# A change to a kernel

A Trainium2 kernel in Tile. Each change is traced through the code before it is run; then its result is given, and at the end why.

## The inputs

From the reference program:

~~~python
D_MODEL = 1024
BATCH = 1
SEQ = 512
DEPTH = 2
EPS = 1e-6
D_FF = 2816
CONV_WIDTH = 4
D_RG = D_MODEL // 2
RG_BLOCKS = 8
RG_C = 8.0
ML_HEADS = 4
D_ML = D_MODEL // 2
ML_HEAD_DIM = D_ML // ML_HEADS
ML_CHUNK = 128
D_AB_IN = 2 * D_RG + 4 * D_ML + 2 * ML_HEADS
NSA_HEADS = 16
NSA_GROUPS = 4
NSA_HEAD_DIM = 64
NSA_KV = NSA_GROUPS * NSA_HEAD_DIM
NSA_WIDTH = NSA_HEADS * NSA_HEAD_DIM
CMP_BLOCK = 32
CMP_STRIDE = 16
CMP_HIDDEN = 256
SEL_BLOCK = 64
SEL_TOPN = 8
WINDOW = 256
NSA_QBLOCK = 64
NSA_BRANCHES = 3
D_NSA_IN = NSA_WIDTH + 6 * NSA_KV + NSA_BRANCHES * NSA_HEADS
FORCED_SCORE = 1e6
N_EVEN = (DEPTH + 1) // 2
N_ODD = DEPTH // 2
kernel_name = "hybrid_rglru_mlstm_nsa_macaron"
~~~

The reference program's inputs, by name, type and shape:

~~~text
x: float32 [1, 512, 1024]
ffn1_norm: float32 [2, 1024]
ffn1_w_gu: float32 [2, 1024, 5632]
ffn1_w_down: float32 [2, 2816, 1024]
mix_norm: float32 [2, 1024]
ffn2_norm: float32 [2, 1024]
ffn2_w_gu: float32 [2, 1024, 5632]
ffn2_w_down: float32 [2, 2816, 1024]
ab_w_in: float32 [1, 1024, 3080]
rg_conv_w: float32 [1, 4, 512]
rg_conv_b: float32 [1, 512]
rg_w_r: float32 [1, 8, 64, 64]
rg_b_r: float32 [1, 512]
rg_w_i: float32 [1, 8, 64, 64]
rg_b_i: float32 [1, 512]
rg_lambda: float32 [1, 512]
ml_conv_w: float32 [1, 4, 1024]
ml_conv_b: float32 [1, 1024]
ml_b_i: float32 [1, 4]
ml_b_f: float32 [1, 4]
ml_norm: float32 [1, 512]
ab_w_out: float32 [1, 1024, 1024]
nsa_w_in: float32 [1, 1024, 2608]
nsa_pe_k: float32 [1, 32, 64]
nsa_k_w1: float32 [1, 2048, 256]
nsa_k_b1: float32 [1, 256]
nsa_k_w2: float32 [1, 256, 64]
nsa_pe_v: float32 [1, 32, 64]
nsa_v_w1: float32 [1, 2048, 256]
nsa_v_b1: float32 [1, 256]
nsa_v_w2: float32 [1, 256, 64]
nsa_b_gate: float32 [1, 48]
nsa_w_out: float32 [1, 1024, 1024]
final_norm: float32 [1024]
~~~

## The kernel

This version passes the check below. Parts that the changes do not touch are left out, as marked.

~~~python
import math
from contextlib import ExitStack
import concourse.bass as bass
import concourse.tile as tile
from concourse import mybir
F32 = mybir.dt.float32
F32R = mybir.dt.float32r
AF = mybir.ActivationFunctionType
OP = mybir.AluOpType
P = 128
T = 512
NT = T // P
D = 1024
KT = D // P
DFF = 2816
JT = DFF // P
EPS = 1e-6
BIG = 1e30
CW = 1024
BW = 4 * 516
RAWB = 2
AHEAD = 60
PSB = 4
NCMP = 31
PRM = {}
def _prm_columns():
    n = 0
    for name, w in (
        ("ffn1_norm0", 8), ("ffn1_norm1", 8), ("mix_norm0", 8), ("mix_norm1", 8),
        ("ffn2_norm0", 8), ("ffn2_norm1", 8), ("final_norm", 8),
        ("rg_conv_w", 16), ("rg_conv_b", 4), ("rg_b_r", 4), ("rg_b_i", 4), ("rg_lambda", 4),
        ("ml_conv_w", 32), ("ml_conv_b", 8), ("ml_norm", 4), ("ml_b_i", 1), ("ml_b_f", 1),
        ("k_b1", 2), ("v_b1", 2), ("pe_k", 16), ("pe_v", 16), ("b_gate", 1),
    ):
        PRM[name] = n
        n += w
    return n
NPRM = _prm_columns()
def build(tc, a, out, stages=("f0a", "ab", "f0b", "f1a", "nsa", "f1b")):
    nc = tc.nc
    with ExitStack() as ctx:
        cp = ctx.enter_context(tc.tile_pool(name="cp", bufs=1))
        bp = ctx.enter_context(tc.tile_pool(name="bp", bufs=1))
        wp = ctx.enter_context(tc.tile_pool(name="wp", bufs=3))
        tp = ctx.enter_context(tc.tile_pool(name="tp", bufs=2))
        pp = ctx.enter_context(tc.tile_pool(name="pp", bufs=8, space=bass.MemoryType.PSUM))
        X = [cp.tile([P, T], F32, name=f"X{i}", tag=f"X{i}") for i in range(KT)]
        prm = cp.tile([P, NPRM], F32, name="prm")
        ones = cp.tile([P, 2], F32, name="ones")
        ident = cp.tile([P, P], F32, name="ident")
        acc = cp.tile([P, T], F32, name="acc")
        R = cp.tile([P, T], F32, name="R")
        Rcol = cp.tile([P, NT], F32, name="Rcol")
        def blk(i, dt, name):
            return bp.tile([P, BW], dt, name=name, tag=f"b{i}")
        def slots(blocks, dt, name):
            return [t[:, s * T:(s + 1) * T] for t in (blk(b, dt, f"{name}{b}") for b in blocks) for s in range(4)]
        def col(name, i=0, rows=P):
            c = PRM[name] + i
            return prm[:rows, c:c + 1]
        def psum():
            return pp.tile([P, T], F32, name="ps", bufs=PSB)
        def psum3():
            return pp.tile([P, T], F32, name="pf", bufs=1)
        def psum2():
            return pp.tile([P, T], F32, name="pt", bufs=7 - PSB)
        nc.sync.dma_start(prm, a["prm"])
        nc.vector.memset(ones, 1.0)
        nc.gpsimd.memset(ident, 0.0)
        nc.gpsimd.affine_select(out=ident, in_=ident, compare_op=OP.not_equal, fill=1.0,
                                base=0, pattern=[[-1, P]], channel_multiplier=1)
        def operand(b):
            x = slots((b, b + 1, b + 2, b + 3), F32R, "x")
            return x[:8], x[8:]
        def prep(i, g, x, sq=True):
            gc = col(g, i)
            xh, xl = x[0][i], x[1][i]
            nc.scalar.activation(xh, X[i], AF.Copy, scale=gc)
            nc.vector.scalar_tensor_tensor(xl, X[i], gc, xh.bitcast(F32), op0=OP.mult, op1=OP.subtract)
            if sq:
                square(i)
        def square(i):
            if i == 0:
                nc.scalar.activation(acc, X[i], AF.Square)
            else:
                sq = tp.tile([P, T], F32, name="t2", bufs=3)
                nc.scalar.activation(sq, X[i], AF.Square)
                nc.gpsimd.tensor_add(acc, acc, sq)
        def rsqrt(dst, ms):
            t = tp.tile([P, 16], F32, name="rt")[:, :ms.shape[1]]
            nc.scalar.activation(t, ms, AF.Sqrt)
            nc.vector.reciprocal(dst, t)
            nc.vector.tensor_mul(t, dst, dst)
            nc.vector.tensor_mul(t, t, ms)
            nc.vector.tensor_scalar(t, t, -0.5, 1.5, op0=OP.mult, op1=OP.add)
            nc.vector.tensor_mul(dst, dst, t)
        def rms():
            ps = psum()
            for t in range(NT):
                nc.tensor.matmul(ps[:, 2 * t:2 * t + 2], acc[:, t * P:(t + 1) * P], ones, start=True, stop=True)
            ms = tp.tile([P, NT], F32, name="ms")
            nc.vector.tensor_scalar(ms, ps[:, 0:2 * NT:2], 1.0 / D, EPS, op0=OP.mult, op1=OP.add)
            rsqrt(Rcol, ms)
            ps = psum()
            for t in range(NT):
                nc.tensor.matmul(ps[:, t * P:(t + 1) * P], Rcol[:, t:t + 1].to_broadcast([P, P]), ident,
                                 start=True, stop=True)
            nc.scalar.activation(R, ps, AF.Copy)
        def wraw(src, n=CW):
            raw = wp.tile([P, CW], F32, name="raw", bufs=RAWB)
            nc.sync.dma_start(raw[:, :n], src)
            return raw
        def wload(src, n=CW, eng=None):
            with tc.high_priority(offset=AHEAD):
                raw = wraw(src, n)
                hi = wp.tile([P, CW], F32R, name="whi")
                lo = wp.tile([P, CW], F32R, name="wlo")
                nc.scalar.activation(hi[:, :n], raw[:, :n], AF.Copy)
                (eng or nc.vector).tensor_sub(lo[:, :n], raw[:, :n], hi[:, :n].bitcast(F32))
            return hi, lo
        def mm3(ps, wh, wl, xh, xl, start, stop):
            nc.tensor.matmul(ps, wh, xh, start=start, stop=False)
            nc.tensor.matmul(ps, wh, xl, start=False, stop=False)
            nc.tensor.matmul(ps, wl, xh, start=False, stop=stop)
        def proj(src, x, eng=None, ps=None):
            hi, lo = wload(src, eng=eng)
            ps = ps or psum()
            for k in range(KT):
                mm3(ps, hi[:, k * P:(k + 1) * P], lo[:, k * P:(k + 1) * P], x[0][k], x[1][k],
                    k == 0, k == KT - 1)
            return ps
        early = {}
        def ahead(x, name, ids):
            for i in ids:
                early[name, i] = proj(a[name][i], x)
            rms()
        def fm(x, name, i, eng=None, ps=None):
            return early.pop((name, i), None) or proj(a[name][i], x, eng, ps)
        def proj_tok(src, x):
            pss = [psum() for _ in range(NT)]
            for c in range(KT // 2):
                hi, lo = wload(src[c])
                for kk in range(2):
                    k = 2 * c + kk
                    wh, wl = hi[:, kk * T:(kk + 1) * T], lo[:, kk * T:(kk + 1) * T]
                    for t in range(NT):
                        xh = x[0][k][:, t * P:(t + 1) * P]
                        xl = x[1][k][:, t * P:(t + 1) * P]
                        nc.tensor.matmul(pss[t], xh, wh, start=k == 0, stop=False)
                        nc.tensor.matmul(pss[t], xl, wh, start=False, stop=False)
                        nc.tensor.matmul(pss[t], xh, wl, start=False, stop=k == KT - 1)
            return pss
        def ffn(wgu, wd, x, hb, nxt):
            hs = slots(hb, F32R, "h")
            HH, HL = hs[0::2], hs[1::2]
            for j in range(JT):
                gh, gl = wload(wgu[j, 0])
                uh, ul = wload(wgu[j, 1])
                pg, pu = psum(), psum2()
                seq = [(k, w) for k in range(KT) for w in range(2)]
                if j:
                    seq.sort(key=lambda e: e[1])
                for k, w in seq:
                    ks = slice(k * P, (k + 1) * P)
                    ps, hi, lo = ((pg, gh, gl), (pu, uh, ul))[w]
                    mm3(ps, hi[:, ks], lo[:, ks], x[0][k], x[1][k], k == 0, k == KT - 1)
                if j == 0:
                    rms()
                t1 = tp.tile([P, T], F32, name="t1", bufs=3)
                t2 = tp.tile([P, T], F32, name="t2", bufs=3)
# ... lines 171 to 174 left out
                hh, hl = HH[j], HL[j]
                nc.scalar.activation(hh, t2, AF.Copy)
                nc.vector.tensor_sub(hl, t2, hh.bitcast(F32))
            for i in range(KT):
                ps = psum()
                for c0 in range(0, JT, 8):
                    n = min(8, JT - c0)
                    hi, lo = wload(wd[i, :, c0 * P:(c0 + n) * P], n * P)
                    for k in range(n):
                        kk = c0 + k
                        mm3(ps, hi[:, k * P:(k + 1) * P], lo[:, k * P:(k + 1) * P], HH[kk], HL[kk],
                            kk == 0, kk == JT - 1)
                nc.vector.scalar_tensor_tensor(X[i], ps, 0.5, X[i], op0=OP.mult, op1=OP.add)
                nxt(i)
        def out_proj(w, yh, yl, nxt, lead):
            for i0, n in ((0, lead), *((i, 1) for i in range(lead, KT))):
                ts = [(i, *wload(w[i]), psum()) for i in range(i0, i0 + n)]
                for half in range(2):
                    for _, hi, lo, ps in ts:
                        for k in range(4 * half, 4 * half + 4):
                            mm3(ps, hi[:, k * P:(k + 1) * P], lo[:, k * P:(k + 1) * P], yh[k], yl[k],
                                k == 0, k == KT - 1)
                for i, _, _, ps in ts:
                    nc.vector.tensor_add(X[i], ps, X[i])
                    nxt(i)
        def ab(x, nxt):
            NH = 4
# ... lines 202 to 208 left out
            EP, KQ = slots((15,), F32, "ep"), slots((16,), F32, "kq")
# ... lines 210 to 212 left out
            C = misc[:, :NH * 129].rearrange("p (h e) -> p h e", h=NH)
            h4 = lambda s: s.rearrange("p (h t) -> p h t", h=NH)
            mask = cp.tile([P, P], F32, name="mlmask")
# ... lines 216 to 219 left out
            sp = cp.tile([P, 4], F32, name="sp")
            w1 = cp.tile([P, 4], F32, name="spw1")
            w2 = cp.tile([P, 4], F32, name="spw2")
            w3 = cp.tile([P, 4], F32, name="spw3")
# ... lines 224 to 237 left out
            nc.vector.tensor_scalar(sp, w3, 4.0, None, op0=OP.mult)
            def conv(ps, w, i, n, b, dst, y):
                nc.vector.tensor_mul(y, ps, R)
                nc.scalar.activation(dst, y, AF.Identity, scale=col(w, 3 * n + i), bias=col(b, i))
                for s in range(1, 4):
                    nc.vector.scalar_tensor_tensor(dst[:, s:], y[:, :T - s], col(w, (3 - s) * n + i), dst[:, s:],
                                                   op0=OP.mult, op1=OP.add)
            wg = NUM.rearrange("p c h e -> p (c h e)")[:, :8 * P]
            nc.sync.dma_start(wg, a["rg_gates"])
            def rg_conv(i):
                ps = fm(x, "ab_fm", i)
                y = tp.tile([P, T], F32, name="t2", bufs=3)
                conv(ps, "rg_conv_w", i, 4, "rg_conv_b", rg[i % 2][0], y)
            def rg_scan(i):
                y = tp.tile([P, T], F32, name="t2", bufs=3)
# ... lines 253 to 266 left out
            M, LI, Z, E_ = (misc[q:q + 4, 516:516 + T] for q in (0, 32, 64, 96))
            G, LF, Bc = (misc[q:q + 4, 516 + T:516 + 2 * T] for q in (0, 32, 64))
            EM = misc[0:4, 516 + 2 * T:516 + 3 * T]
            O4 = ones[0:4, 0:1].to_broadcast([4, T])
            gcol = cp.tile([P, NT, 8], F32, name="gcol")
# ... lines 272 to 290 left out
            def gate_cols():
                ps = psum2()
                for c in range(NT):
                    cs = slice(c * P, (c + 1) * P)
                    nc.tensor.transpose(ps[:, c * 8:c * 8 + 4], G[:, cs], ident[:4, :4])
                    nc.tensor.transpose(ps[:, c * 8 + 4:c * 8 + 8], EM[:, cs], ident[:4, :4])
                nc.vector.tensor_copy(gcol, ps[:, :NT * 8])
            def qk(i):
                ps = fm(x, "ab_fm", 5 + i, nc.gpsimd)
                y = tp.tile([P, T], F32, name="t2", bufs=3)
                dst = qT[:, i] if i < 4 else kT[:, i - 4]
                conv(ps, "ml_conv_w", i, 8, "ml_conv_b", dst, y)
                nc.scalar.activation(dst, dst, AF.Silu)
            def out_gate(i):
                ps = fm(x, "ab_fm", 13 + i, nc.gpsimd)
                z = tp.tile([P, T], F32, name="t1", bufs=3)
                nc.vector.tensor_mul(z, ps, R)
                nc.scalar.activation(z, z, AF.Sigmoid)
                nc.vector.tensor_scalar(sig_o[:, i], z, col("ml_norm", i), None, op0=OP.mult)
            def rg_out(i):
                ps = fm(x, "ab_fm", 17 + i, nc.gpsimd)
                z = tp.tile([P, T], F32, name="t1", bufs=3)
                nc.vector.tensor_mul(z, ps, R)
                nc.scalar.activation(z, z, AF.Gelu_apprx_tanh)
                nc.vector.tensor_mul(z, z, hs[i])
                nc.scalar.activation(yah[i], z, AF.Copy)
                nc.vector.tensor_sub(yal[i], z, yah[i].bitcast(F32))
# ... lines 318 to 331 left out
            SC = 128 ** -0.5
            mlast = None
            for c in range(NT):
# ... lines 335 to 342 left out
                mlast = tp.tile([P, NH], F32, name="mlast")
                nc.vector.tensor_copy(mlast, h4(pm)[:, :, P - 1])
                if c:
                    Dt = h4(tp.tile([P, T], F32, name="t2", bufs=3))
# ... lines 347 to 375 left out
            YB = [blk(b, F32R, n)[:, :4 * T].rearrange("p (h t) -> p h t", h=NH) for b, n in ((6, "ybh"), (7, "ybl"))]
            n16 = lambda name: cp.tile([P, NT, NH], F32, name=name)
# ... lines 378 to 392 left out
            for c in range(NT):
# ... lines 394 to 398 left out
                z = h4(tp.tile([P, T], F32, name="t2", bufs=3))
# ... lines 400 to 404 left out
        def nsa(x, nxt):
# ... lines 406 to 408 left out
            KH = slots((4,), F32R, "kh")
            b5, b6, b7 = (blk(b, F32R, f"k{b}") for b in (5, 6, 7))
            KL = [b5[:, m * T:(m + 1) * T] for m in range(2)]
            VC = b5[:, 2 * T:3 * T].rearrange("p (g e) -> p g e", g=NG)
            kw = [t[:, n * 576:(n + 1) * 576] for t in (b6, b7) for n in range(3)]
            KWH, KWL = kw[0:4], kw[4:6]
            V = [t[:, n * 1024:(n + 1) * 1024].rearrange("p (b g e) -> p b g e", b=2, g=NG)
                 for t in (blk(b, F32R, f"v{b}") for b in (8, 9)) for n in range(2)]
            PB = [blk(b, F32, f"pb{b}") for b in (14, 15, 16)]
            TT = [t[:, :5 * 256].rearrange("p (g t) -> p g t", g=5) for t in PB[:2]]
            HID = PB[2][:, 0:4 * 124]
# ... lines 420 to 422 left out
            MC = PB[1][:, 1792:1920].rearrange("p (t n) -> p t n", t=NT)
            PC = [t.rearrange("p (r n) -> p r n", r=2)
                  for t in (PB[1][:, 1920:1984], PB[1][:, 1984:2048], PB[2][:, 1792:1856], PB[2][:, 1856:1920])]
            MS = cp.tile([P, T], F32, name="MS")
            MW = cp.tile([P, 3 * P], F32, name="MW")
            valid0 = cp.tile([P, 2], F32, name="valid0")
# ... lines 429 to 434 left out
            nc.gpsimd.affine_select(out=MW[:, 2 * P:], in_=MW[:, 2 * P:], compare_op=OP.is_ge, fill=BIG,
                                    base=0, pattern=[[-1, P]], channel_multiplier=1)
            nc.gpsimd.memset(MC, 0.0)
            nc.gpsimd.affine_select(out=MC, in_=MC, compare_op=OP.is_ge, fill=BIG,
                                    base=-31, pattern=[[P, NT], [-16, 32]], channel_multiplier=1)
            nc.gpsimd.memset(valid0, 1.0)
            nc.gpsimd.affine_select(out=valid0, in_=valid0, compare_op=OP.is_ge, fill=0.0,
                                    base=-31, pattern=[[0, 2]], channel_multiplier=1)
            nc.sync.dma_start(w2, a["cmp_w2"])
            def cmp_in(kv, m):
                tt = TT[kv]
                ps = fm(x, "nsa_fm", 2 * kv + m)
                for gg in range(2):
                    g, rr = 2 * m + gg, half[gg]
                    nc.vector.tensor_mul(tt[top, g], ps[rr, 0::2], R[rr, 0::2])
                    nc.vector.tensor_mul(tt[bot, g], ps[rr, 1::2], R[rr, 1::2])
            hid = {}
            def cmp_hidden(kv, w1, pe, b1):
                tt = TT[kv]
                nc.gpsimd.memset(tt[:, 4], 0.0)
                nc.gpsimd.tensor_copy(tt[:, 4, 0:16], prm[:, PRM[pe]:PRM[pe] + 16])
                p2 = [psum2(), psum2()]
                for c in range(4):
                    w = wraw(a[w1][c])
                    for q in range(4):
                        n = 4 * c + q
                        for m in range(2):
                            nc.tensor.matmul(p2[m][:, :155].rearrange("p (g n) -> p g n", g=5),
                                             w[:, q * 256 + m * P:q * 256 + (m + 1) * P],
                                             tt[:, :, n:n + 8 * 30 + 1:8], start=n == 0, stop=n == 15)
                    yield
                hid[kv] = []
                for m in range(2):
                    bb = tp.tile([P, 1], F32, name="cb")
                    nc.vector.tensor_add(bb, p2[m][:, 124:125], col(b1, m))
                    ht = HID[:, (2 * kv + m) * 124:(2 * kv + m + 1) * 124]
                    nc.scalar.activation(ht, p2[m][:, :124], AF.Gelu_apprx_tanh, bias=bb)
                    hid[kv].append(ht)
                yield
            def cmp_keys(hid):
                for K in kw:
                    for c0 in (31, 575):
                        nc.scalar.activation(K[:, c0:c0 + 1], MS[:, 0:1], AF.Copy)
                ps = psum2()
                for m in range(2):
                    nc.tensor.matmul(ps[:, :124], w2[:, m * P:(m + 1) * P], hid[m], start=m == 0, stop=m == 1)
                for g in range(NG):
                    rr = half[g % 2]
                    kc = ps[:, g * NCMP:(g + 1) * NCMP]
                    for c0 in (0, 544):
                        d = slice(c0, c0 + NCMP)
                        nc.scalar.activation(KWH[g][:, d], kc, AF.Copy)
                        nc.vector.tensor_sub(KWL[g // 2][rr, d], kc[rr], KWH[g][rr, d].bitcast(F32))
            def cmp_values(hid):
                nc.scalar.activation(VC[0:32], MS[0:32].rearrange("p (g e) -> p g e", g=NG), AF.Copy, scale=0.0)
                ps = psum2()
                for g in range(NG):
                    for m in range(2):
                        nc.tensor.matmul(ps[:NCMP, g * H2:(g + 1) * H2], hid[m][:, g * NCMP:(g + 1) * NCMP],
                                         w2[:, 2 * P + m * H2:2 * P + (m + 1) * H2], start=m == 0, stop=m == 1)
                vc = ps[:NCMP, :256].rearrange("p (g e) -> p g e", g=NG)
                nc.scalar.activation(VC[:NCMP, :, 0:H2], vc, AF.Copy)
                nc.vector.tensor_sub(VC[:NCMP, :, H2:P], vc, VC[:NCMP, :, 0:H2].bitcast(F32))
            def keys(br, m):
                ps = fm(x, "nsa_fm", 4 + 2 * br + m, nc.gpsimd if m else None, psum3() if m else None)
                y = tp.tile([P, T], F32, name="t1", bufs=3)
                nc.vector.tensor_mul(y, ps, R)
                kl = KL[m] if br == 0 else KWL[m][:, 32:544]
                for gg in range(2):
                    g, own, oth = 2 * m + gg, half[gg], half[1 - gg]
                    kh = KH[g] if br == 0 else KWH[g][:, 32:544]
                    nc.scalar.activation(kh[own], y[own], AF.Copy)
                    nc.scalar.activation(kh[oth], y[own], AF.Copy)
                    nc.vector.tensor_sub(kl[own], y[own], kh[own].bitcast(F32))
            def values():
                pss = proj_tok(a["nsa_v"], x)
                for t in range(NT):
                    pv = pss[t].rearrange("p (b g e) -> p b g e", b=2, g=NG)
                    nc.scalar.activation(V[t][:, :, :, 0:H2], pv, AF.Copy, scale=Rcol[:, t:t + 1])
                    nc.vector.scalar_tensor_tensor(V[t][:, :, :, H2:P], pv, Rcol[:, t:t + 1],
                                                   V[t][:, :, :, 0:H2].bitcast(F32), op0=OP.mult, op1=OP.subtract)
            def gates():
                ps = proj(a["nsa_fm"][8], x)
                gz = tp.tile([P, T], F32, name="t1", bufs=3)
                nc.vector.tensor_mul(gz[:48], ps[:48], R[:48])
                nc.scalar.activation(gz[:48], gz[:48], AF.Sigmoid, bias=col("b_gate", rows=48))
                ps = psum2()
                for t in range(NT):
                    nc.tensor.transpose(ps[:, t * 48:(t + 1) * 48], gz[:48, t * P:(t + 1) * P], ident[:48, :48])
                nc.vector.tensor_copy(gate, ps[:, :NT * 48].rearrange("p (t c) -> p t c", t=NT))
            QH = {}
            def queries(m):
                g = m // 2
                if m % 2 == 0:
                    QH[g] = slots((10 + g % 2,), F32R, "q")
                ps = fm(x, "nsa_fm", 9 + m, nc.gpsimd if m > 1 else None, psum3())
                y = tp.tile([P, T], F32, name="t1", bufs=3)
                nc.vector.scalar_tensor_tensor(y, ps, -0.125, R, op0=OP.mult, op1=OP.mult)
                for par in range(2):
                    q = QH[g][2 * (m % 2) + par]
                    own, oth = half[par], half[1 - par]
                    nc.scalar.activation(q[own], y[own], AF.Copy)
                    if par == g % 2:
                        nc.vector.tensor_sub(q[oth], y[own], q[own].bitcast(F32))
                    else:
                        nc.scalar.activation(q[oth], y[own], AF.Copy)
                        nc.vector.tensor_sub(q[own], y[own], q[own].bitcast(F32))
            OB = {}
            cnt = [0, 0, 0]
            def room(n):
                b, at = cnt[1], cnt[2]
                if at + n > ring[b].shape[1]:
                    b, at = (b + 1) % len(ring), 0
                cnt[1:] = b, at + n
                return ring[b][:, at:at + n]
            def attend(g, qb, par):
                qs = slice(qb * P, (qb + 1) * P)
                rr = half[g % 2]
                nk = (qb + 1) * P
                nw = min(3, qb + 1) * P
                w0, wwin, wcmp = (160, 0, 384) if qb == 3 else (0, 32, 0)
                n1, n2 = max(256, nk), max(256, nw + 32)
                mx = tp.tile([P, 2, 3], F32, name="mx", bufs=4)
                sm = tp.tile([P, 2, 3], F32, name="sm", bufs=4)
                cf = tp.tile([P, 2, 3], F32, name="cf", bufs=4)
                pc = PC[cnt[0] % len(PC)]
                pt = []
                for r in range(2):
                    q = QH[g][2 * r + par]
                    Pb = room(nk + nw)
                    p1, p2 = psum(), psum()
                    nc.tensor.matmul(p1[:, :n1], q[:, qs], KH[g][:, :n1], start=True, stop=False)
                    nc.tensor.matmul(p1[:, :n1], q[rr, qs], KL[g // 2][rr, :n1], start=False, stop=True)
                    nc.tensor.matmul(p2[:, :n2], q[:, qs], KWH[g][:, w0:w0 + n2], start=True, stop=False)
                    nc.tensor.matmul(p2[:, :n2], q[rr, qs], KWL[g // 2][rr, w0:w0 + n2], start=False, stop=True)
                    pslc, pw = Pb[:, 0:nk], Pb[:, nk:nk + nw]
                    for b, dst, src, msk in ((0, pc[:, r], p2[:, wcmp:wcmp + 32], MC[:, qb]),
                                             (1, pslc, p1[:, :nk], MS[:, T - nk:]),
                                             (2, pw, p2[:, wwin:wwin + nw], MW[:, 3 * P - nw:])):
                        nc.vector.tensor_tensor_reduce(out=dst, in0=src, in1=msk, scale=1.0, scalar=3e38,
                                                       op0=OP.add, op1=OP.min, accum_out=mx[:, r, b:b + 1])
                        nc.scalar.activation(dst, dst, AF.Exp, scale=-1.0, bias=mx[:, r, b:b + 1],
                                             accum_out=sm[:, r, b:b + 1])
                    pt.append((pc[:, r], pslc, pw))
                cnt[0] += 1
                gt = gate[:, qb, 12 * g:12 * g + 12].rearrange("p (r s b) -> p r s b", s=2, b=3)[:, :, par]
                nc.vector.reciprocal(cf, sm)
                nc.vector.tensor_mul(cf, cf, gt)
                if qb == 0:
                    nc.vector.tensor_mul(cf[:, :, 0], cf[:, :, 0], valid0)
                for b in (1, 2):
                    for r in range(2):
                        w = pt[r][b].shape[1]
                        nc.gpsimd.tensor_mul(pt[r][b], pt[r][b], cf[:, r, b:b + 1].to_broadcast([P, w]))
                nc.gpsimd.tensor_mul(pc, pc, cf[:, :, 0:1].to_broadcast([P, 2, 32]))
                po = psum2()
                kb0 = max(0, qb - 2)
                blocks = [(1, V[k][:, 0, g], k * P) for k in range(qb + 1)]
                blocks += [(2, V[k][:, 1, g], (k - kb0) * P) for k in range(kb0, qb + 1)]
                pairs = [blocks[n:n + 2] for n in range(0, len(blocks), 2)] + [[(0, VC[0:32, g], 0)]]
                for n, pair in enumerate(pairs):
                    kk = 32 if pair[0][0] == 0 else P
                    w = len(pair) * 2 * P
                    px = psum2()
                    for m, (b, _, off) in enumerate(pair):
                        for r in range(2):
                            nc.tensor.transpose(px[:kk, (2 * m + r) * P:(2 * m + r + 1) * P],
                                                pt[r][b][:, off:off + kk], ident)
                    ph = tp.tile([P, T], F32, name="t1", bufs=3).bitcast(F32R)
                    pl = tp.tile([P, T], F32, name="t2", bufs=3).bitcast(F32R)
                    nc.scalar.activation(ph[:kk, :w], px[:kk, :w], AF.Copy)
                    nc.vector.tensor_sub(pl[:kk, :w], px[:kk, :w], ph[:kk, :w].bitcast(F32))
                    for m, (_, v, _) in enumerate(pair):
                        ms = slice(m * 2 * P, (m + 1) * 2 * P)
                        nc.tensor.matmul(po[:, :2 * P], v, ph[:kk, ms], start=n == 0 and m == 0, stop=False)
                        nc.tensor.matmul(po[:, :2 * P], v, pl[:kk, ms], start=False,
                                         stop=n == len(pairs) - 1 and m == len(pair) - 1)
                if g not in OB:
                    OB[g] = blk((12, 13, 0, 1)[g], F32R, f"o{g}")[:, :4 * T].rearrange("p (k t) -> p k t", k=4)
                o = tp.tile([P, T], F32, name="t2", bufs=3)[:H2, :2 * P]
                nc.scalar.activation(o, po[H2:, :2 * P], AF.Copy)
                nc.vector.tensor_add(o, po[:H2, :2 * P], o)
                oh, ol = OB[g][half[par], 0:2, qs], OB[g][half[par], 2:4, qs]
                o = o.rearrange("p (k t) -> p k t", k=2)
                nc.vector.tensor_copy(oh, o)
                nc.vector.tensor_sub(ol, o, oh.bitcast(F32))
            def out_half(m, nxt):
                for i in range(KT):
                    hi, lo = wload(a["nsa_out"][i][:, m * 4 * P:(m + 1) * 4 * P], 4 * P)
                    ps = psum() if m else psum3()
                    for k in range(4):
                        ob = OB[2 * m + k // 2]
                        mm3(ps, hi[:, k * P:(k + 1) * P], lo[:, k * P:(k + 1) * P], ob[:, k % 2], ob[:, 2 + k % 2],
                            k == 0, k == 3)
                    nc.vector.tensor_add(X[i], ps, X[i])
                    if nxt:
                        nxt(i)
            ahead(x, "nsa_fm", (0, 1, 2))
            for kv in range(2):
                for m in range(2):
                    cmp_in(kv, m)
            hk, hv = cmp_hidden(0, "k_w1", "pe_k", "k_b1"), cmp_hidden(1, "v_w1", "pe_v", "v_b1")
            for f in (lambda: keys(0, 0), lambda: keys(1, 0), values, lambda: queries(0)):
                next(hk)
                f()
            next(hk)
            for f in (lambda: cmp_keys(hid[0]), lambda: queries(1), gates):
                next(hv)
                f()
            next(hv)
            next(hv)
            cmp_values(hid[1])
            fill = {0: [lambda: queries(2), lambda: queries(3), lambda: keys(0, 1), lambda: keys(1, 1)],
                    1: [lambda: queries(4), lambda: queries(5), lambda: queries(6), lambda: queries(7)],
                    2: [], 3: [lambda: out_half(0, None)]}
            ring += [wp.tile([P, CW], F32, name="seg", tag=t) for t in ("whi", "wlo")]
            for g in range(NG):
                if g == 2:
                    ring[3:] = []
                    cnt[1:] = 0, 0
                    ring += [blk(b, F32, f"pb{b}")[:, 0:1792] for b in (2, 3)]
                for qb in range(NT):
                    for par in range(2):
                        attend(g, qb, par)
                for f in fill[g]:
                    f()
            out_half(1, nxt)
        plan = {"f0a": "ffn1_norm0", "ab": "mix_norm0", "f0b": "ffn2_norm0",
                "f1a": "ffn1_norm1", "nsa": "mix_norm1", "f1b": "ffn2_norm1"}
        stages = list(stages)
        base = 0
        x = operand(base)
        for i in range(KT):
            nc.sync.dma_start(X[i], a["xT"][:, i])
            prep(i, plan[stages[0]], x, False)
        for i in range(KT):
            square(i)
        for n, st in enumerate(stages):
            nbase = 4 if st == "nsa" else base
            xn = []
            def nxt(i, n=n, nbase=nbase, xn=xn):
                if n + 1 == len(stages):
                    square(i)
                else:
                    if not xn:
                        xn.append(operand(nbase))
                    prep(i, plan[stages[n + 1]], xn[0])
            if st == "ab":
                ab(x, nxt)
            elif st == "nsa":
                nsa(x, nxt)
            else:
                f = {"f0a": 0, "f0b": 1, "f1a": 2, "f1b": 3}[st]
                hb = list(range(4, 15)) if base == 0 else list(range(4)) + list(range(8, 15))
                ffn(a["wgu"][f], a["wd"][f], x, hb, nxt)
            base = nbase
            x = xn[0] if xn else None
        rms()
        for i in range(KT):
            y = tp.tile([P, T], F32, name="t1", bufs=3)
            nc.vector.scalar_tensor_tensor(y, X[i], col("final_norm", i), R, op0=OP.mult, op1=OP.mult)
            nc.sync.dma_start(out[:, i], y)
def layout(inputs):
# ... lines 698 to 700 left out
    r = {}
    r["xT"] = v["x"][0].T.reshape(KT, P, T).transpose(1, 0, 2)
    def mtiles(w):
        k, m = w.shape
        return w.reshape(k // P, P, m // P, P).transpose(2, 1, 0, 3).reshape(m // P, P, k)
    def padded(w):
        z = np.zeros((w.shape[0], P), f)
        z[:, :w.shape[1]] = w
        return z
    gus, wds = [], []
    for n in range(2):
        for nm in ("ffn1", "ffn2"):
            gus.append(mtiles(v[nm + "_w_gu"][n]).reshape(2, JT, P, D).transpose(1, 0, 2, 3))
            wds.append(mtiles(v[nm + "_w_down"][n]))
    r["wgu"], r["wd"] = np.stack(gus), np.stack(wds)
    w = v["ab_w_in"][0]
# ... lines 717 to 719 left out
    r["ab_fm"] = np.concatenate([mtiles(w[:, 0:512]), mtiles(wif), mtiles(w[:, 1024:2048]),
                                 mtiles(w[:, 2560:3072]), mtiles(w[:, 512:1024])])
    tok = lambda w: w.reshape(4, 2, P, T).transpose(0, 2, 1, 3).reshape(4, P, 2 * T)
    r["ab_v"] = tok(w[:, 2048:2560])
    r["ab_out"] = mtiles(v["ab_w_out"][0])
# ... lines 725 to 731 left out
    r["nsa_fm"] = np.concatenate([mtiles(w[:, 1024:1280]), mtiles(w[:, 1280:1536]), mtiles(w[:, 1536:1792]),
                                  mtiles(w[:, 2048:2304]), mtiles(padded(w[:, 2560:2608])), mtiles(w[:, 0:1024])])
# ... lines 734 to 741 left out
    def put(name, cols):
        cols = np.asarray(cols)
        prm[:cols.shape[0], PRM[name]:PRM[name] + cols.shape[1]] = cols
# ... lines 745 to 761 left out
def kernel(**inputs):
# ... lines 763 to 767 left out
    aps = {n: nc.dram_tensor(n, x.shape, mybir.dt.from_np(x.dtype), kind="ExternalInput").ap()
           for n, x in arrays.items()}
    out = nc.dram_tensor("out_0_dram", (P, KT, T), F32, kind="ExternalOutput").ap()
# ... lines 771 to 775 left out
~~~

## The check

Each version is built for the chip and then run in the instruction-level simulator with its race detector on. The run must end, and the outputs must be finite and agree with the reference within bounds. A version can fail by a data race, a semaphore race, a deadlock, NaN or inf, wrong values, a read of memory that it has not written, or a refusal by the build. The simulator fills memory that was never written with NaN and refuses most reads of bytes that still belong to an earlier tile. Tile gives a tile its slot at its first write; tiles of one tag take their slots in the order in which the code first writes them, while other ready work may be reordered; a deadlock over slots is found when the kernel is built. The race detector takes semaphore waits and drains, with what follows from them, as order. Queue order serves between TensorE's matmuls and transposes, except in the row-tile case below; on another engine it does not order a compute instruction's write after an earlier compute instruction's read, whatever the distance. It also counts as data races, when nothing orders them, two engines on one PSUM bank and 32-partition quadrant, reads included; two matmuls from different row tiles of one tiling mode into one bank and quadrant; and two Pool instructions in which different Q7 cores both read or both write the same 16 partitions, the cores being counted from each operand's start partition. A wait on an engine's compute instruction covers its earlier compute instructions. Most reads of SBUF or PSUM bytes last written under another tensor's name are refused, padding included.

## Change 1, to the kernel above

~~~diff
--- before.py
+++ after.py
@@ -20,7 +20,7 @@
 BW = 4 * 516
 RAWB = 2
 AHEAD = 60
-PSB = 4
+PSB = 5
 NCMP = 31
 PRM = {}
 def _prm_columns():
@@ -61,9 +61,9 @@
         def psum():
             return pp.tile([P, T], F32, name="ps", bufs=PSB)
         def psum3():
-            return pp.tile([P, T], F32, name="pf", bufs=1)
+            return pp.tile([P, T], F32, name="ps", bufs=PSB)
         def psum2():
-            return pp.tile([P, T], F32, name="pt", bufs=7 - PSB)
+            return pp.tile([P, T], F32, name="pt", bufs=8 - PSB)
         nc.sync.dma_start(prm, a["prm"])
         nc.vector.memset(ones, 1.0)
         nc.gpsimd.memset(ident, 0.0)
@@ -134,6 +134,16 @@
             for i in ids:
                 early[name, i] = proj(a[name][i], x)
             rms()
+        def proj_steps(src, x, eng, done):
+            hi, lo = wload(src, eng=eng)
+            ps = psum()
+            for k in range(KT):
+                mm3(ps, hi[:, k * P:(k + 1) * P], lo[:, k * P:(k + 1) * P], x[0][k], x[1][k],
+                    k == 0, k == KT - 1)
+                if k < KT - 1:
+                    yield
+            done(ps)
+            yield
         def fm(x, name, i, eng=None, ps=None):
             return early.pop((name, i), None) or proj(a[name][i], x, eng, ps)
         def proj_tok(src, x):
@@ -495,8 +505,8 @@
                 vc = ps[:NCMP, :256].rearrange("p (g e) -> p g e", g=NG)
                 nc.scalar.activation(VC[:NCMP, :, 0:H2], vc, AF.Copy)
                 nc.vector.tensor_sub(VC[:NCMP, :, H2:P], vc, VC[:NCMP, :, 0:H2].bitcast(F32))
-            def keys(br, m):
-                ps = fm(x, "nsa_fm", 4 + 2 * br + m, nc.gpsimd if m else None, psum3() if m else None)
+            def keys(br, m, ps=None):
+                ps = ps or proj(a["nsa_fm"][4 + 2 * br + m], x)
                 y = tp.tile([P, T], F32, name="t1", bufs=3)
                 nc.vector.tensor_mul(y, ps, R)
                 kl = KL[m] if br == 0 else KWL[m][:, 32:544]
@@ -523,11 +533,11 @@
                     nc.tensor.transpose(ps[:, t * 48:(t + 1) * 48], gz[:48, t * P:(t + 1) * P], ident[:48, :48])
                 nc.vector.tensor_copy(gate, ps[:, :NT * 48].rearrange("p (t c) -> p t c", t=NT))
             QH = {}
-            def queries(m):
+            def queries(m, ps=None):
+                ps = ps or proj(a["nsa_fm"][9 + m], x)
                 g = m // 2
                 if m % 2 == 0:
                     QH[g] = slots((10 + g % 2,), F32R, "q")
-                ps = fm(x, "nsa_fm", 9 + m, nc.gpsimd if m > 1 else None, psum3())
                 y = tp.tile([P, T], F32, name="t1", bufs=3)
                 nc.vector.scalar_tensor_tensor(y, ps, -0.125, R, op0=OP.mult, op1=OP.mult)
                 for par in range(2):
@@ -540,14 +550,21 @@
                         nc.scalar.activation(q[oth], y[own], AF.Copy)
                         nc.vector.tensor_sub(q[own], y[own], q[own].bitcast(F32))
             OB = {}
-            cnt = [0, 0, 0]
-            def room(n):
-                b, at = cnt[1], cnt[2]
-                if at + n > ring[b].shape[1]:
-                    b, at = (b + 1) % len(ring), 0
-                cnt[1:] = b, at + n
-                return ring[b][:, at:at + n]
-            def attend(g, qb, par):
+            cnt = [0]
+            live = {}
+            def room(u, n):
+                for b in sorted(range(len(ring)), key=lambda b: -sum(l[0] == b for l in live.values())):
+                    at = 0
+                    for lo, hi in sorted(l[1:] for l in live.values() if l[0] == b):
+                        if at + n <= lo:
+                            break
+                        at = max(at, hi)
+                    if at + n <= 1792:
+                        live[u] = (b, at, at + n)
+                        return ring[b][:, at:at + n]
+                raise ValueError("no room")
+            def scores(u):
+                g, qb, par = u
                 qs = slice(qb * P, (qb + 1) * P)
                 rr = half[g % 2]
                 nk = (qb + 1) * P
@@ -558,28 +575,31 @@
                 sm = tp.tile([P, 2, 3], F32, name="sm", bufs=4)
                 cf = tp.tile([P, 2, 3], F32, name="cf", bufs=4)
                 pc = PC[cnt[0] % len(PC)]
+                cnt[0] += 1
                 pt = []
+                Pu = room(u, 2 * (nk + nw))
                 for r in range(2):
                     q = QH[g][2 * r + par]
-                    Pb = room(nk + nw)
+                    Pb = Pu[:, r * (nk + nw):(r + 1) * (nk + nw)]
                     p1, p2 = psum(), psum()
                     nc.tensor.matmul(p1[:, :n1], q[:, qs], KH[g][:, :n1], start=True, stop=False)
                     nc.tensor.matmul(p1[:, :n1], q[rr, qs], KL[g // 2][rr, :n1], start=False, stop=True)
                     nc.tensor.matmul(p2[:, :n2], q[:, qs], KWH[g][:, w0:w0 + n2], start=True, stop=False)
                     nc.tensor.matmul(p2[:, :n2], q[rr, qs], KWL[g // 2][rr, w0:w0 + n2], start=False, stop=True)
                     pslc, pw = Pb[:, 0:nk], Pb[:, nk:nk + nw]
-                    for b, dst, src, msk in ((0, pc[:, r], p2[:, wcmp:wcmp + 32], MC[:, qb]),
-                                             (1, pslc, p1[:, :nk], MS[:, T - nk:]),
-                                             (2, pw, p2[:, wwin:wwin + nw], MW[:, 3 * P - nw:])):
+                    for b, dst, src, msk in ((1, pslc, p1[:, :nk], MS[:, T - nk:]),
+                                             (2, pw, p2[:, wwin:wwin + nw], MW[:, 3 * P - nw:]),
+                                             (0, pc[:, r], p2[:, wcmp:wcmp + 32], MC[:, qb])):
                         nc.vector.tensor_tensor_reduce(out=dst, in0=src, in1=msk, scale=1.0, scalar=3e38,
                                                        op0=OP.add, op1=OP.min, accum_out=mx[:, r, b:b + 1])
                         nc.scalar.activation(dst, dst, AF.Exp, scale=-1.0, bias=mx[:, r, b:b + 1],
                                              accum_out=sm[:, r, b:b + 1])
                     pt.append((pc[:, r], pslc, pw))
-                cnt[0] += 1
-                gt = gate[:, qb, 12 * g:12 * g + 12].rearrange("p (r s b) -> p r s b", s=2, b=3)[:, :, par]
+                    if r == 0:
+                        yield
                 nc.vector.reciprocal(cf, sm)
-                nc.vector.tensor_mul(cf, cf, gt)
+                nc.vector.tensor_mul(cf, cf, gate[:, qb, 12 * g:12 * g + 12]
+                                     .rearrange("p (r s b) -> p r s b", s=2, b=3)[:, :, par])
                 if qb == 0:
                     nc.vector.tensor_mul(cf[:, :, 0], cf[:, :, 0], valid0)
                 for b in (1, 2):
@@ -587,12 +607,18 @@
                         w = pt[r][b].shape[1]
                         nc.gpsimd.tensor_mul(pt[r][b], pt[r][b], cf[:, r, b:b + 1].to_broadcast([P, w]))
                 nc.gpsimd.tensor_mul(pc, pc, cf[:, :, 0:1].to_broadcast([P, 2, 32]))
-                po = psum2()
+                probs[u] = pt
+                yield
+            def outputs(u):
+                g, qb, par = u
+                qs = slice(qb * P, (qb + 1) * P)
+                pt = probs.pop(u)
                 kb0 = max(0, qb - 2)
                 blocks = [(1, V[k][:, 0, g], k * P) for k in range(qb + 1)]
                 blocks += [(2, V[k][:, 1, g], (k - kb0) * P) for k in range(kb0, qb + 1)]
                 pairs = [blocks[n:n + 2] for n in range(0, len(blocks), 2)] + [[(0, VC[0:32, g], 0)]]
-                for n, pair in enumerate(pairs):
+                parts = []
+                def turn(pair):
                     kk = 32 if pair[0][0] == 0 else P
                     w = len(pair) * 2 * P
                     px = psum2()
@@ -604,35 +630,48 @@
                     pl = tp.tile([P, T], F32, name="t2", bufs=3).bitcast(F32R)
                     nc.scalar.activation(ph[:kk, :w], px[:kk, :w], AF.Copy)
                     nc.vector.tensor_sub(pl[:kk, :w], px[:kk, :w], ph[:kk, :w].bitcast(F32))
-                    for m, (_, v, _) in enumerate(pair):
+                    parts.append((kk, ph, pl))
+                po = []
+                def add(n):
+                    kk, ph, pl = parts[n]
+                    for m, (_, v, _) in enumerate(pairs[n]):
                         ms = slice(m * 2 * P, (m + 1) * 2 * P)
-                        nc.tensor.matmul(po[:, :2 * P], v, ph[:kk, ms], start=n == 0 and m == 0, stop=False)
-                        nc.tensor.matmul(po[:, :2 * P], v, pl[:kk, ms], start=False,
-                                         stop=n == len(pairs) - 1 and m == len(pair) - 1)
+                        nc.tensor.matmul(po[0][:, :2 * P], v, ph[:kk, ms], start=n == 0 and m == 0, stop=False)
+                        nc.tensor.matmul(po[0][:, :2 * P], v, pl[:kk, ms], start=False,
+                                         stop=n == len(pairs) - 1 and m == len(pairs[n]) - 1)
+                for n, pair in enumerate(pairs):
+                    turn(pair)
+                    yield
+                    if n == 0:
+                        po.append(psum2())
+                    else:
+                        add(n - 1)
+                        yield
+                live.pop(u)
+                add(len(pairs) - 1)
                 if g not in OB:
                     OB[g] = blk((12, 13, 0, 1)[g], F32R, f"o{g}")[:, :4 * T].rearrange("p (k t) -> p k t", k=4)
                 o = tp.tile([P, T], F32, name="t2", bufs=3)[:H2, :2 * P]
-                nc.scalar.activation(o, po[H2:, :2 * P], AF.Copy)
-                nc.vector.tensor_add(o, po[:H2, :2 * P], o)
+                nc.scalar.activation(o, po[0][H2:, :2 * P], AF.Copy)
+                nc.vector.tensor_add(o, po[0][:H2, :2 * P], o)
                 oh, ol = OB[g][half[par], 0:2, qs], OB[g][half[par], 2:4, qs]
                 o = o.rearrange("p (k t) -> p k t", k=2)
                 nc.vector.tensor_copy(oh, o)
                 nc.vector.tensor_sub(ol, o, oh.bitcast(F32))
-            def out_half(m, nxt):
+                yield
+            probs = {}
+            def out_half(m, nxt, ps=psum):
                 for i in range(KT):
                     hi, lo = wload(a["nsa_out"][i][:, m * 4 * P:(m + 1) * 4 * P], 4 * P)
-                    ps = psum() if m else psum3()
+                    acc_ = ps()
                     for k in range(4):
                         ob = OB[2 * m + k // 2]
-                        mm3(ps, hi[:, k * P:(k + 1) * P], lo[:, k * P:(k + 1) * P], ob[:, k % 2], ob[:, 2 + k % 2],
+                        mm3(acc_, hi[:, k * P:(k + 1) * P], lo[:, k * P:(k + 1) * P], ob[:, k % 2], ob[:, 2 + k % 2],
                             k == 0, k == 3)
-                    nc.vector.tensor_add(X[i], ps, X[i])
+                        yield
+                    nc.vector.tensor_add(X[i], acc_, X[i])
                     if nxt:
                         nxt(i)
-            ahead(x, "nsa_fm", (0, 1, 2))
-            for kv in range(2):
-                for m in range(2):
-                    cmp_in(kv, m)
             hk, hv = cmp_hidden(0, "k_w1", "pe_k", "k_b1"), cmp_hidden(1, "v_w1", "pe_v", "v_b1")
             for f in (lambda: keys(0, 0), lambda: keys(1, 0), values, lambda: queries(0)):
                 next(hk)
@@ -644,21 +683,52 @@
             next(hv)
             next(hv)
             cmp_values(hid[1])
-            fill = {0: [lambda: queries(2), lambda: queries(3), lambda: keys(0, 1), lambda: keys(1, 1)],
-                    1: [lambda: queries(4), lambda: queries(5), lambda: queries(6), lambda: queries(7)],
-                    2: [], 3: [lambda: out_half(0, None)]}
-            ring += [wp.tile([P, CW], F32, name="seg", tag=t) for t in ("whi", "wlo")]
-            for g in range(NG):
-                if g == 2:
-                    ring[3:] = []
-                    cnt[1:] = 0, 0
-                    ring += [blk(b, F32, f"pb{b}")[:, 0:1792] for b in (2, 3)]
-                for qb in range(NT):
-                    for par in range(2):
-                        attend(g, qb, par)
-                for f in fill[g]:
-                    f()
-            out_half(1, nxt)
+            def fillers():
+                for f, n, m in ((queries, 11, 2), (queries, 12, 3), (keys, 5, (0, 1)), (keys, 7, (1, 1)),
+                                (queries, 13, 4), (queries, 14, 5), (queries, 15, 6), (queries, 16, 7)):
+                    m = m if isinstance(m, tuple) else (m,)
+                    yield from proj_steps(a["nsa_fm"][n], x, nc.gpsimd, lambda ps, f=f, m=m: f(*m, ps))
+            units = [(g, qb, par) for g in range(NG) for qb in range(NT) for par in range(2)]
+            work, more = fillers(), out_half(0, None)
+            left = [64, 32]
+            def fill(n):
+                for _ in range(n):
+                    if left[0]:
+                        left[0] -= 1
+                        next(work)
+                    elif left[1] and stage[0] >= 2:
+                        left[1] -= 1
+                        next(more)
+            stage = [0]
+            LEAD = 2
+            with tc.manual_schedule(engines={mybir.EngineType.PE}):
+                for u in units[:LEAD]:
+                    for _ in scores(u):
+                        fill(2)
+                for n, u in enumerate(units):
+                    stage[0] = u[0]
+                    if n == 16:
+                        assert not left[0]
+                        ring += [blk(b, F32, f"pb{b}")[:, 0:1792] for b in (2, 3)]
+                    sc = scores(units[n + LEAD]) if n + LEAD < len(units) else iter(())
+                    ou = outputs(u)
+                    quota = -(-left[0] // (15 - n)) if left[0] else -(-left[1] // (32 - n))
+                    pieces = 2 * (u[1] + 1) + 2
+                    done = 0
+                    for k, _ in enumerate(ou):
+                        if k in (0, 2):
+                            next(sc, None)
+                        want = min(quota, -(-quota * (k + 1) // pieces))
+                        fill(want - done)
+                        done = max(done, want)
+                    for _ in sc:
+                        pass
+                    fill(quota - done)
+                fill(100)
+            for _ in more:
+                pass
+            for _ in out_half(1, nxt):
+                pass
         plan = {"f0a": "ffn1_norm0", "ab": "mix_norm0", "f0b": "ffn2_norm0",
                 "f1a": "ffn1_norm1", "nsa": "mix_norm1", "f1b": "ffn2_norm1"}
         stages = list(stages)
~~~

### Trace

1. Hunks in order.
- PSB goes 4 to 5. Tag `ps` gets 5 banks; `psum3` moves from tag `pf` to `ps`; `pt` gets 8-5 = 3.
- `proj_steps` is added: a stepped projection on `wload` and one `ps` bank.
- `keys` and `queries` take an optional `ps`, else call `proj`; `fm` is no longer used in them.
- `room` becomes an allocator over `ring` with a `live` table; `attend` splits into the generators `scores` and `outputs`, and the branch order becomes 1, 2, 0.
- `out_half` becomes a generator with `acc_ = ps()`.
- The lines `ahead(x, "nsa_fm", (0, 1, 2))` and the double loop over `cmp_in(kv, m)` are deleted.
- The driver becomes `fillers`, `fill` and an interleaved loop under `tc.manual_schedule`; the `seg` tiles on `whi`/`wlo` go away.

2. PSUM total: 5 + 3 = 8 banks, with no `pf`. Before, 4 + 1 + 3 = 8. The pool fits. `values` takes four `ps` at once, within five. `cmp_hidden` holds two `pt` in `p2` while `gates` or `cmp_keys` takes one: three of three, unchanged.

3. `room`: is there always space? A unit takes 2*(nk+nw): qb 0 gives 512, qb 1 gives 1024, qb 2 gives 2*(384+384) = 1536, qb 3 gives 2*(512+384) = 1792. `scores(units[n + LEAD])` claims at k = 0 of `outputs(u)`, when n and n+1 are live. Two units occupy at most two ring entries, so with three entries a third is always empty and 1792 fits. The initial `ring` is in a left-out line; the old `ring[3:] = []` shows three base entries. For those entries the `raise` is not met.

4. Filler counts. The lead consumes 2 units * 2 yields * 2 = 8 of 64 steps, leaving 56. n = 0: ceil(56/15) = 4. n = 6: 32 left, ceil(32/9) = 4. n = 13: 4 left, ceil(4/2) = 2. n = 14: 2. At n = 15 `left[0]` is 0, so there is no division by zero, and `assert not left[0]` at n = 16 holds. The `fillers` generator yields 8 per projection (7 plus the one after `done`), 8 projections, 64. `out_half(0)` yields 32, matching `left[1]`.

5. Are `QH` and `KH` ready for each unit? g = 1 is first scored at n = 6, when 32 steps are done; queries 2 and 3 end at step 16. g = 2 is first scored at n = 14, with at least 60 done; queries 4 and 5 end at step 48 and the second keys at 32. g = 3 is scored from n = 22. All are written before they are read in code order.

6. Can the slot of block 11 deadlock? `queries(6)` makes `QH[3]` on b11 at step 56, during n = 11, while units 14 and 15 still read `QH[1]` later, at n = 12 and 13. The first write of `QH[3]` must wait for those matmuls. What does that hold up? Only `y` on tag `t1` (one of three); the `ps` bank is freed once `y` is made. The outputs in between need two `ph`: `turn(n)` takes a slot freed by `add(n-2)`, which is earlier in TensorE order. `QH[3]` is not read by TensorE before n = 22. There is no cycle. Block 10 is easier: `QH[2]` comes at step 40 (n = 7), and the last reader of `QH[0]`, unit 7, is scored at n = 5.

7. `pt` inside `outputs`: `px0`, then `po`, then `px1`, `px2`. Each `px` is freed by the activation and subtraction of its own `turn`, neither of which needs a later TensorE instruction, apart from the `ph`/`pl` slots counted in step 6. `ps`: one filler bank is held, four are left for `p1`, `p2` pairs, which are drained by VectorE. This closes on the printed order.

8. Now the deleted lines. Who writes `TT` for g = 0..3? The writers are in `cmp_in`: `nc.vector.tensor_mul(tt[top, g], ps[rr, 0::2], R[rr, 0::2])` and its `bot` partner. `cmp_in` is a nested function, and its only printed call was in the deleted loop. Does the new driver call it elsewhere? `fillers` lists only `queries` and `keys`, with weight tiles 11, 12, 5, 7, 13 to 16; the lead-in list holds keys(0,0), keys(1,0), `values`, queries(0), `cmp_keys`, queries(1), `gates`. Tiles 0 to 3 of `nsa_fm` are projected nowhere. The left-out lines 406-408, 420-422 and 429-434 stand before the `def cmp_in`, so they cannot call it.

9. Who reads `TT`? `cmp_hidden(0, ...)` runs at the first `next(hk)`. It writes `nc.gpsimd.memset(tt[:, 4], 0.0)` and copies 16 columns of `prm` into `tt[:, 4, 0:16]`, so only columns 1024..1279 of `TT[0]` are written. Then the first matmul takes `tt[:, :, n:n + 8 * 30 + 1:8]`, with n = 0: all five g, 31 columns each, that is columns 0, 8, ..., 240 of each 256. For g = 0..3 these are columns 0..1023 of `pb14`, unwritten.

10. What lies there? `PB[0]` is block 14. In f1a base is 0, so `hb = list(range(4, 15))` includes 14: 11 blocks of 4 slots give 44 = 2*22 slots, all used by `HH` and `HL`. So the bytes were last written under the name `h14`. Does the slot exist for the read at build? Yes: the memset of `tt[:, 4]` is a first write of `pb14`, so Tile places the tile and nothing printed stops the build. The read in the simulator then hits bytes that belong to an earlier tile and is refused. `TT[1]` on block 15 (`ep` earlier) would meet the same at `next(hv)`.

11. Second consequence of the deletion: `ahead` ended in `rms()`, so `R` and `Rcol` for this stage are no longer made. `R` still holds the value of the f1a stage, written under its own name, so reading it is legal but wrong; `keys`, `values` and `queries` would all be scaled wrongly. This would give finite wrong values, but only in a run that gets to the end.

12. New operands: `po[0][H2:, ...]` and the others are renamings of the old ones. How `tc.manual_schedule` takes this driver is left open; nothing printed shows it refusing.

13. Weighing. The unwritten `TT` columns are read on every schedule by the first compression matmul, early in the nsa stage, before attention. Wrong `R` shows only at the final comparison. The remaining risk is a build refusal or a slot cycle under manual scheduling, for which no cycle was found. The forecast is a refused read of memory still holding another tile's data.

Verdict before the run: it reads memory that it has not written, or goes out of bounds (chance of passing: 2 in 100).

### Result

The version read memory that it had not written, or went out of bounds.

~~~text
RuntimeError: Attempt to read data for sbuf tensor pb14_8654 (id: 1025) accessed memory that's potentially conflicting with
  - h14_6357 (line 55, 
~~~

## Trying a fix

Steps 8 to 10 found this: `pb14_8654` is `PB[0]`, which holds `TT[0]`, and `h14_6357` is f1a's block 14; the message is cut after `line 55, `. Restoring both deleted callers supplies `TT[0]` and `TT[1]`, plus step 11's `R` and `Rcol`.

~~~diff
--- before.py
+++ after.py
@@ -673,4 +673,8 @@
                     if nxt:
                         nxt(i)
+            ahead(x, "nsa_fm", (0, 1, 2))
+            for kv in range(2):
+                for m in range(2):
+                    cmp_in(kv, m)
             hk, hv = cmp_hidden(0, "k_w1", "pe_k", "k_b1"), cmp_hidden(1, "v_w1", "pe_v", "v_b1")
             for f in (lambda: keys(0, 0), lambda: keys(1, 0), values, lambda: queries(0)):
~~~

The four `cmp_in` calls write columns 0 to 1023 of both `TT` views before `cmp_hidden` reads them, and `rms` renews the scales. `ahead` holds three `ps` banks and `rms` takes two in turn, within five. The build already placed the interleaved driver, so a slot cycle is unlikely. What remains is a race or wrong value in the attention code, which the early refusal hid; its allocator and counts hold by reading. Chance of passing: 87 in 100.

The patched version passed the check.

The run confirms that the two restored callers remove the refused read and that the rest of the stage passes; the patched version was not run on a chip. The patch cures the fault and keeps the interleaved driver, giving up no part of the change except the deletion itself. No run separated the `TT` writes from the renewed `rms()`. The calls could stand elsewhere before the first `next(hk)`, once `PB` exists.

## Why change 1 failed

The rule that decides is the check's: most reads of bytes last written under another tensor's name are refused, and this matmul's read is one of them. Before the change, the `cmp_in` loop wrote all the columns for g = 0 to 3 ahead of `cmp_hidden`, which itself writes only `tt[:, 4]`.

A chip would be harmed too (not run): by the code, the key compression would run on stale f1a activations and give wrong numbers.

The trace in hindsight. The forecast was right, and steps 8 to 10 decided it. Step 4 is false at "n = 13: 4 left, ceil(4/2) = 2. n = 14: 2": at n = 11 the quota is 12/4 = 3, so n = 13 has 6 left and quota 3, and n = 14 has 3. Step 6 is false at "during n = 11": 55 steps are done after n = 11, so step 56 falls in n = 12. Step 7's "`px0`, then `po`, then `px1`, `px2`" is the order of the `tile()` calls. `po` is first written in `add(0)`, after `turn(1)`, and a slot is given at the first write, so the slots go to `px0`, `px1`, `po`, then `px2`. None of these touches the cause. Step 3 inferred three base ring entries from the old `ring[3:] = []`, their own line being left out, and step 12 left `tc.manual_schedule` open; the patched version shows that neither the `raise` nor a refusal is met, nor a slot deadlock of the kind weighed in steps 6 and 7. Step 11's second fault, stale `R`, is absent from the patched version.

To carry over. When a change restructures a stage's driver, list each call that the removed lines made and the new ones do not, even where the helper is still called in another stage, and find who now writes the buffers it filled, including what it did on the side, here `rms()` inside `ahead`.
